# A change to a kernel

A Trainium2 kernel in Tile. Each change is traced through the code before it is run; then its result is given, and at the end why.

## The inputs

From the reference program:

~~~python
D_MODEL = 1024
BATCH = 1
SEQ = 2048
DEPTH = 1
GRID_W = 64
CTX_LEN = 256
NA_HEADS = 8
NA_HEAD_DIM = 64
NA_WIDTH = NA_HEADS * NA_HEAD_DIM
NA_WIN_ROWS = 8
NA_WIN_COLS = 16
RW_HEADS = 8
RW_HEAD_DIM = 64
RW_WIDTH = RW_HEADS * RW_HEAD_DIM
MIX_WIDTH = NA_WIDTH + RW_WIDTH
DECAY_LORA = 64
AAA_LORA = 64
GATE_LORA = 128
RW_PROJ = 3 * RW_WIDTH + 2 * DECAY_LORA + AAA_LORA + GATE_LORA
IN_PROJ = 3 * NA_WIDTH + RW_PROJ
D_FF = -(-8 * D_MODEL // (3 * 256)) * 256
NORM_EPS = 1e-6
RW_GN_EPS = 64e-5
kernel_name = 'hybrid_na_rwkv7_prefix_dit_layer'
_first_inputs = setup_inputs
~~~

The reference program's inputs, by name, type and shape:

~~~text
x: float32 [1, 2048, 1024]
c: float32 [1, 1024]
ctx: float32 [1, 256, 1024]
c_ctx: float32 [1024]
norm1_g: float32 [1, 1024]
norm2_g: float32 [1, 1024]
w_ada: float32 [1, 1024, 6144]
b_ada: float32 [1, 6144]
w_in: float32 [1, 1024, 3392]
na_q_g: float32 [1, 64]
na_k_g: float32 [1, 64]
na_rpb: float32 [1, 8, 15, 31]
rw_mu_prev: float32 [1, 1856]
rw_mu_next: float32 [1, 1856]
rw_w0: float32 [1, 2, 512]
rw_w_up: float32 [1, 2, 64, 512]
rw_a0: float32 [1, 2, 512]
rw_a_up: float32 [1, 2, 64, 512]
rw_g_up: float32 [1, 128, 512]
rw_k_k: float32 [1, 512]
rw_k_a: float32 [1, 512]
rw_r_k: float32 [1, 8, 64]
rw_ln_g: float32 [1, 512]
rw_ln_b: float32 [1, 512]
w_out: float32 [1, 1024, 1024]
ffn_w_in: float32 [1, 1024, 5632]
ffn_w_out: float32 [1, 2816, 1024]
~~~

## The kernel

This version passes the check below. Parts that the changes do not touch are left out, as marked.

~~~python
import math
import math
from contextlib import ExitStack
import numpy as np
import concourse.bass as bass
import concourse.tile as tile
from concourse import mybir
from concourse.masks import make_identity
F32 = mybir.dt.float32
F32R = mybir.dt.float32r
AF = mybir.ActivationFunctionType
ALU = mybir.AluOpType
AX = mybir.AxisListType
PSUM = bass.MemoryType.PSUM
DRAM = bass.MemoryType.DRAM
P = 128
T = 2048
L = 256
# ... lines 19 to 22 left out
HD = 64
# ... lines 24 to 34 left out
def setup(k, ctx, tc, I):
    nc = tc.nc
    k.tc, k.nc, k.I = tc, nc, I
    k.const = ctx.enter_context(tc.tile_pool(name="const", bufs=1))
# ... lines 39 to 41 left out
    k.ident = k.const.tile([P, P], F32, name="ident")
# ... lines 43 to 61 left out
def phase1(k):
    tc, nc, I = k.tc, k.nc, k.I
    with ExitStack() as ctx:
# ... lines 65 to 70 left out
        pt = ctx.enter_context(tc.tile_pool(name="pt", bufs=2, space=PSUM))
# ... lines 72 to 85 left out
        def load_u(b):
            t0, n = blocks[b]
            src = I["x"] if b < 4 else I["ctx"]
# ... lines 89 to 102 left out
        def make_u(b):
            n = blocks[b][1]
            st = 0 if b < 4 else 1
            for kk in range(KD):
# ... lines 107 to 110 left out
                nc.scalar.activation(uf[:, :n], tp[:, :n], AF.Identity, scale=s1[:, st, kk:kk + 1],
                                     bias=b1[:, st, kk:kk + 1])
# ... lines 113 to 116 left out
        for kk in range(KD):
# ... lines 118 to 173 left out
        class CM:
# ... lines 175 to 178 left out
            def block(s, b):
# ... lines 180 to 188 left out
                if s.prev:
                    pb, po, pacc = s.prev
# ... lines 191 to 247 left out
        nc.vector.tensor_scalar(nkk, vcol(k, "kk", 0, 4), -1.0, None, op0=ALU.mult)
# ... lines 249 to 363 left out
        builds = Jobs(load_build, work_build, 1)
        pmod = pm.tile([P, 512], F32, tag="pmod", name="pmod")
        ada_acc = []
        def load_ada(g, kk):
            wt = k.wp.tile([P, 512], F32, tag="w", name="wada2")
            nc.sync.dma_start(out=wt, in_=I["w_ada"][kk * P:(kk + 1) * P, 2048 + g * 512:2560 + g * 512])
# ... lines 370 to 383 left out
        def load_group(c0):
            ws = []
            for i in range(0, KD, 2):
                raw = k.rw.tile([P, 2, 256], F32, tag="raw", name="rawt")
                nc.sync.dma_start(out=raw, in_=w_in[i * P:(i + 2) * P, c0:c0 + 256].rearrange("(k p) c -> p k c", p=P))
                for j in range(2):
                    w = k.wp.tile([P, 2, 256], F32R, tag="w", name="wt")
                    nc.scalar.activation(w[:, 0, :], raw[:, j, :], AF.Copy)
# ... lines 392 to 394 left out
        def group(c0, ws, bs, post, beside=lambda: None):
            for b in bs:
                for j in range(0, blocks[b][1] // P, 2):
# ... lines 398 to 406 left out
                    post(acc, tok0(b) + j * P, c0 % 512)
                    beside()
        def store_grid(dst, pattern, rows, **sizes):
            v = dst[L:TT] if dst.shape[0] == TT else dst
            v = v.rearrange(pattern, **sizes)
            def f(t, c, o):
                for e in range(2):
                    if t < L:
                        nc.sync.dma_start(out=dst[t + e * P:t + (e + 1) * P, c:c + 256], in_=o[:, 256 * e:256 * e + 256])
                        continue
                    r = (t - L) // 64 + 2 * e
                    for i in range(2):
                        nc.sync.dma_start(out=v[(r + i) // rows, (r + i) % rows][..., c:c + 256],
                                          in_=o[64 * i:64 * i + 64, 256 * e:256 * e + 256])
            return f
        def post_copy(store):
            def f(acc, t, c):
                o = k.t2.tile([P, 512], F32, tag="t2", name="cp")
                nc.scalar.activation(o, acc, AF.Copy)
                store(t, c, o)
            return f
        def post_norm(store):
            def f(acc, t, c):
# ... lines 430 to 432 left out
                nc.vector.tensor_reduce(ss, o.rearrange("p (h d) -> p h d", h=8), axis=AX.X, op=ALU.add)
                nc.vector.tensor_scalar(ss, ss, 1.0 / HD, 1e-6, op0=ALU.mult, op1=ALU.add)
                nc.gpsimd.tensor_tensor(ss, ss, mhalf[:, 0:8], op=ALU.pow)
                nc.vector.tensor_tensor(o.rearrange("p (h d) -> p h d", h=8), acc.rearrange("p (h d) -> p h d", h=8),
                                        ss[:, :, None].to_broadcast([P, 8, HD]), op=ALU.mult)
# ... lines 438 to 446 left out
        def ctx_group(c0, post):
            ws = load_group(c0)
            return lambda: group(c0, ws, [4], post)
# ... lines 450 to 467 left out
        def beside():
            count[0] += 1
            if count[0] % 2:
                builds.run(1)
# ... lines 472 to 492 left out
        for hp, (c0, post) in enumerate(((512, p_k), (768, p_k), (1024, p_v), (0, p_q))):
            tile_(key(hp))
            tile_(rec(hp))
            group(c0, load_group(c0), [0, 1, 2, 3], post, beside)
            tile_(val(hp))
        group(256, load_group(256), [0, 1, 2, 3], p_q, beside)
        tile_(CM(*CG))
        run_deferred(True)
        while builds.todo or builds.ready:
            builds.run(1)
        run_deferred(True)
        nc.vector.tensor_tensor(k.modc, pmod[:, 0:32], vcol(k, "bada", 16, 32), op=ALU.add)
        for i_, o in ((0, 0), (1, 24)):
            tp = pt.tile([P, 512], F32, tag="tp", name="gtp")
            nc.tensor.transpose(tp[0:8, 0:P], k.modc[:, o:o + 8], k.ident)
            g8 = sp.tile([8, P], F32, tag="g8", name="g8", bufs=1)
            nc.vector.tensor_copy(g8, tp[0:8, 0:P])
            nc.sync.dma_start(out=k.d_gate[i_:i_ + 1, :].rearrange("o (k p) -> (o k) p", p=P), in_=g8)
# ... lines 511 to 525 stand in the diff
        with ExitStack() as ctx:
            new = lambda n: ctx.enter_context(k.tc.tile_pool(name=n, bufs=1))
            new("gap1").tile([P, GAP[0]], F32, name="gap1")
            s.ab = new("ab2")
            new("gap2").tile([P, GAP[1]], F32, name="gap2")
            s.at = new("at2")
            yield from s.stages()
# ... lines 533 to 577 stand in the diff
            transposes(kr, z[0], 2)
            yield "run", ("ACT", -0.3)
            nc.scalar.activation(kc, z[0][:, 0:L], AF.Copy)
# ... lines 581 to 587 stand in the diff
                n1, n2 = 2 * S.nk, 2 * S.nk + 4
                sg = at.tile([P, 12, P], F32, tag="sg", name="sg")
                nc.sync.dma_start(out=sg[:, 0:n1], in_=k.d_k[L + 256 * S.g0:L + 256 * (S.g0 + S.nk), cs].rearrange(
                    "(j p) n -> p j n", p=P))
                nc.sync.dma_start(out=sg[:, n1:n2],
# ... lines 593 to 601 stand in the diff
                    yield "run", ("PE", 0.44)
                    transposes(sg[:, i:n1], z[0], min(4, n1 - i))
                    yield "run", ("ACT", -0.52)
                    nc.scalar.activation(S.ks[:, i * P:min(i + 4, n1) * P], z[0][:, 0:min(4, n1 - i) * P], AF.Copy)
                    yield "put", z[0]
                z = []
# ... lines 608 to 676 stand in the diff
        for n in range(64):
            m, b = divmod(n, 4)
            yield "wait", ("operands", m)
            S, at = s.stage[m], s.ab
            nk = S.nk
# ... lines 682 to 705 stand in the diff
NU = 17
SHIFT = 1
NS = 18
def setup2(k):
# ... lines 710 to 716 stand in the diff
    banks = [(0.0, b) for b in banks]
    live = [[0.0, i, g, next(g), 0.0] for i, g in enumerate(streams)]
    while live:
        best, moved = None, False
        for e in list(live):
            while e[3] is not None and e[3][0] != "run":
                op, *args = e[3]
                if op == "post":
                    when[args[0]] = e[0]
                elif op == "put":
                    banks.extend((max(e[0], e[4]), b) for b in args)
                elif op == "get" and len(banks) >= args[1]:
                    banks.sort(key=lambda b: b[0])
                    for t, b in banks[:args[1]]:
                        e[0] = max(e[0], t)
                        args[0].append(b)
                    del banks[:args[1]]
                elif op == "wait" and all(v in when for v in args):
                    e[0] = max([e[0]] + [when[v] for v in args])
                else:
                    break
                e[3] = next(e[2], None)
                moved = True
            if e[3] is None:
                live.remove(e)
            elif e[3][0] == "run":
                key = (max(e[0], free.get(e[3][1][0], 0.0)), e[0] + LATE[e[1]], e[1])
                if best is None or key < best[0]:
                    best = (key, e)
        if best is None:
            assert moved or not live, [e[3] for e in live]
            continue
        e = best[1]
        t0 = e[0]
        for eng, us in e[3][1:]:
            t = max(t0, free.get(eng, 0.0)) if eng != "DMA" else t0
            if eng != "DMA":
                free[eng] = t + abs(us)
            e[4] = t + abs(us) + HOP
            if us > 0:
                e[0] = max(e[0], t + us + HOP)
        e[3] = next(e[2], None)
def phase2(k):
    tc, nc, I = k.tc, k.nc, k.I
    with ExitStack() as ctx:
# ... lines 762 to 768 left out
        ps = [ctx.enter_context(tc.tile_pool(name=f"ps{i}", bufs=1, space=PSUM)) for i in range(8)]
        banks = [ps[4 + i].tile([P, 512], F32, name=f"bank{i}") for i in range(2)]
        pch = [ps[6 + g].tile([P, 2, 4, 64], F32, name=f"pch{g}") for g in range(2)]
        H = (slice(0, 64), slice(64, 128))
# ... lines 773 to 776 left out
        for hf in range(2):
            for dd in range(2):
                for h in range(2):
                    isk = hf != h
                    for m, v in ((0, maskI[H[hf], h, dd]), (1, maskS[H[hf], dd])):
                        if m and not isk:
                            continue
                        base, row, col = 0, -1, 1
                        if dd and isk:
                            base, row = base - 63, 1
                        if dd and not m:
                            base, col = base + 63, -1
                        nc.gpsimd.affine_select(out=v, in_=v, compare_op=ALU.is_gt if m else ALU.is_ge, fill=0.0,
                                                base=base, pattern=[[col, 64]], channel_multiplier=row)
# ... lines 791 to 799 left out
        def builds(w):
            for s in range(NS):
                for hp in (w, w + 2):
                    yield from build(s, hp, w)
        def build(s, hp, w):
            G, j0 = s // 2, 4 * (s % 2)
            u = units[(4 * s + hp + SHIFT) % NU]
            if G > 1:
                yield "wait", ("chain", 2 * G - 3, 0), ("chain", 2 * G - 3, 1)
            if 4 * s + hp >= NU:
                yield "wait", ("chain", (4 * s + hp - NU) // 4, (4 * s + hp - NU) % 4 // 2)
# ... lines 811 to 814 left out
            src = k.d_b[hp, s]
            for h in range(2):
                if s > 1:
                    nc.sync.dma_start(out=u.ga[H[h], h:3:2 - h], in_=src[H[h], 0:512].rearrange(
                        "p (x j t) -> p x j t", x=2, j=4))
                else:
                    nc.sync.dma_start(out=u.ga[H[h], h], in_=src[H[h], 0:256].rearrange("p (j t) -> p j t", j=4))
            bk = bp.tile([P, 4, 128], F32, tag=f"bk{w}", name="bk", bufs=2)
            nc.sync.dma_start(out=bk, in_=src[:, 512:1024].rearrange("p (j t) -> p j t", j=4))
            yield "run", ("DMA", 3.0)
            N = 128 if s > 1 else 64
            for h in range(2):
                z = []
                yield "get", z, 1
                yield "run", ("PE", 1.0)
                gp = z[0].rearrange("p (j t) -> p j t", j=4)
                for j in range(4):
                    nc.tensor.matmul(gp[:, j, 0:N], bk[H[h], j], u.ga[H[h], h:3:2 - h, j, :] if s > 1 else
                                     u.ga[H[h], h, j, :], start=True, stop=True)
                yield "run", ("ACT", -0.43), ("DVE", -0.34)
                ko = H[1 - h]
                for i in range(2):
                    p0 = slice(64 * h + 32 * i, 64 * h + 32 * i + 32)
                    nc.scalar.activation(lx[p0, hp, j0:j0 + 4, 0:64 - 32 * i], gp[p0, :, 32 * i:64], AF.Copy)
                dc = "p (d c) t -> p d c t"
                nc.vector.tensor_tensor(u.ga[ko, h].rearrange(dc, d=2), gp[ko, :, 0:64].rearrange(dc, d=2),
                                        maskS[ko, :, None, :].to_broadcast([64, 2, 2, 64]), op=ALU.mult)
                if s > 1:
                    yield "run", ("DVE", -0.34)
                    nc.vector.tensor_tensor(u.gb[:, h].rearrange(dc, d=2), gp[:, :, 64:128].rearrange(dc, d=2),
                                            maskI[:, h, :, None, :].to_broadcast([P, 2, 2, 64]), op=ALU.mult)
                yield "put", z[0]
            yield "post", ("built", s, hp)
        def lates(g):
            for m in range(2 * NS):
                s, c = divmod(m, 2)
                if m > 1:
                    yield "wait", ("chunk", m - 2, g)
                bk = bl.tile([P, 2, 2, P], F32, tag="bkl", name="bkl")
                for q in range(2):
                    nc.sync.dma_start(out=bk[:, q], in_=k.d_b[2 * g + q, s, :, 512:1024].rearrange(
                        "p (d c x) -> c p d x", d=2, c=2)[c])
                yield "run", ("DMA", 3.0)
                z = []
                yield "get", z, 1
                yield "run", ("PE", 0.45)
                for q in range(2):
                    for dd in range(2):
                        nc.tensor.transpose(z[0][:, (2 * q + dd) * P:(2 * q + dd + 1) * P], bk[:, q, dd], k.ident)
                tt = TT_[m, g] = tp.tile([P, 2, 2, P], F32, tag=f"tt{g}", name="tt", bufs=2)
                yield "run", ("ACT", -0.52)
                nc.scalar.activation(tt.rearrange("p q d x -> p (q d x)"), z[0], AF.Copy)
                yield "put", z[0]
                yield "post", ("late", m, g)
        def inverses():
            for s in range(NS // 2):
                yield ("wait",) + tuple(("built", 2 * s + e, hp) for e in range(2) for hp in range(4))
# ... lines 872 to 892 left out
                for q in range(4, 32, 4):
                    m, n = q, 32 - q
                    yield "run", ("DVE", 0.2 + 9 * m * n / 960)
                    tv = tmp[:, :4 * m * n].rearrange("p (a b c) -> p a b c", a=m, c=4)
                    rv = red[:, :m * n].rearrange("p (a b) -> p a b", a=m)
                    nc.vector.tensor_tensor(tv, x[:, 0:m, None, q:q + 4].to_broadcast([P, m, n, 4]),
                                            x[:, q:q + 4, q:32].rearrange("p c b -> p b c")[:, None].to_broadcast(
                                                [P, m, n, 4]), op=ALU.mult)
                    nc.vector.tensor_reduce(rv, tv, axis=AX.X, op=ALU.add)
                    nc.vector.tensor_tensor(x[:, 0:m, q:32], x[:, 0:m, q:32], rv, op=ALU.add)
                yield "run", ("DVE", 2.4)
# ... lines 904 to 908 left out
                for h in range(2):
                    p0 = slice(64 * h + 32, 64 * h + 64)
                    for i in range(2):
                        nc.scalar.activation(lx[p0, 2 * i:2 * i + 2, :, 32:64], lx[p0, 2 * i:2 * i + 2, :, 0:32], AF.Copy)
                    nc.gpsimd.memset(lx[p0, :, :, 0:32], 0.0)
                fs = cp.tile([P, 32, 32], F32, tag="lu", name="fs")
                for i in range(2):
# ... lines 916 to 918 left out
                    yield "run", ("PE", 0.7)
# ... lines 920 to 927 left out
                    yield "run", ("PE", 1.0)
# ... lines 929 to 936 left out
                    yield "post", ("inv", s, 2 * i)
                    yield "post", ("inv", s, 2 * i + 1)
        def load_v(m):
            s, c = divmod(m, 2)
            zv = ZV[m] = ch.tile([P, 2, 2, 256], F32, tag="zv", name="zv", bufs=2)
            for h in range(2):
                for dd in range(2):
                    t0 = toks(s)[dd] + 64 * (1 - c if dd else c)
                    nc.sync.dma_start(out=zv[H[1 - h], h, dd, :], in_=k.d_vs[t0:t0 + 64, 256 * h:256 * h + 256])
        def store_y(m):
            s, c = divmod(m, 2)
            zv = ZV.pop(m)
            for h in range(2):
                for dd in range(2):
                    t0 = toks(s)[dd] + 64 * (1 - c if dd else c) - L
                    nc.sync.dma_start(out=k.d_y[dd][t0:t0 + 64, 256 * h:256 * h + 256], in_=zv[H[h], h, dd, :])
        def chains(g):
            z = ch.tile([P, 2, 2, 64], F32, tag=f"z{g}", name="z0", bufs=2)
            nc.gpsimd.memset(z, 0.0)
            if g:
                load_v(0)
                yield "post", ("values", 0)
            yield "run", ("DMA", 2.2)
            for s in range(NS):
                yield "wait", ("inv", s // 2, 2 * g + 1)
                us = [U.pop((s, 2 * g + q)) for q in range(2)]
                for c in range(2):
                    m = 2 * s + c
                    yield "wait", ("values", m), ("late", m, g)
                    if g and m + 1 < 2 * NS:
                        load_v(m + 1)
                        yield "post", ("values", m + 1)
                    z = yield from chain(s, c, g, z, us)
                    yield "post", ("chunk", m, g)
                yield "post", ("chain", s, g)
        dq = [(dd, q) for dd in range(2) for q in range(2)]
        kept = []
        def chain(s, c, g, z, us):
            lx, j0 = LX[s // 2], 4 * (s % 2)
            zv = ZV[2 * s + c]
            tt = TT_.pop((2 * s + c, g))
            rp, up_ = pch[g][:, 0], pch[g][:, 1]
            gs = slice(P * g, P * g + P)
            def slot(h, dd, q):
                return zv[:, h, dd, P * g + 64 * q:P * g + 64 * q + 64]
            def keep():
                for h, copy in ((0, nc.scalar.copy), (1, nc.vector.tensor_copy)):
                    copy(zv[H[h], h, :, gs], up_[H[h]].rearrange("p (d q) n -> p d (q n)", d=2))
            yield "run", ("ACT", 0.27), ("DVE", 0.2)
            nc.scalar.activation(zv[H[0], 0, :, gs], z[H[0]].rearrange("p d q n -> p d (q n)"), AF.Copy)
            nc.vector.tensor_copy(zv[H[1], 1, :, gs], z[H[1]].rearrange("p d q n -> p d (q n)"))
            yield "run", ("PE", 0.57)
            for i, (dd, q) in enumerate(dq):
                for h in range(2):
                    nc.tensor.matmul(rp[H[h], i, :], us[q].ga[:, h, 2 * dd + c, :], slot(h, dd, q),
# ... lines 992 to 994 left out
            nc.scalar.activation(rs, rp, AF.Copy)
            yield "run", ("PE", 0.57)
            for i, (dd, q) in enumerate(dq):
                for h in range(2):
                    nc.tensor.matmul(up_[H[h], i, :], lx[H[h], 2 * g + q, j0 + 2 * dd + c, :], rs[H[h], i, :],
                                     start=True, stop=True)
            yield "run", ("ACT", 0.27), ("DVE", 0.33)
            keep()
            yield "run", ("PE", 0.57)
            for i, (dd, q) in enumerate(dq):
                for h in range(2):
                    nc.tensor.matmul(rp[H[h], i, :], tt[:, q, dd, H[h]], slot(h, dd, q),
                                     start=True, stop=True)
            yield "run", ("DVE", 0.34)
# ... lines 1009 to 1011 left out
            if s > 1:
                yield "run", ("PE", -1.15)
                for i, (dd, q) in enumerate(dq):
                    for h in range(2):
                        nc.tensor.matmul(up_[H[h], i, :], us[q].ga[H[h], 2, 2 * dd + c, :], z[H[h], dd, q, :],
                                         start=True, stop=False)
                    for h in range(2):
                        nc.tensor.matmul(up_[H[h], i, :], us[q].gb[:, h, 2 * dd + c, :], slot(h, dd, q),
                                         start=False, stop=True)
            yield "run", ("DVE", 0.34)
            nc.vector.tensor_tensor(z2v, z2v, k.pc[:, s, g, c, :, None].to_broadcast([P, 4, 64]), op=ALU.mult)
            if s > 1:
                yield "run", ("ACT", -0.54)
                for h in range(2):
                    nc.scalar.copy(zv[H[h], h, :, gs], up_[H[h]].rearrange("p (d q) n -> p d (q n)", d=2))
                kept.append(2 * s + c)
                if kept.count(2 * s + c) == 2:
                    store_y(2 * s + c)
            return z2
        at = Attention(k, ps[:4])
        prepare = at.prepare()
        ahead = next(prepare)
# ... lines 1034 to 1041 stand in the diff
class TimeMixOutput:
    def __init__(s, k, ctx):
        tc, nc, I = k.tc, k.nc, k.I
        s.k = k
        cp = ctx.enter_context(tc.tile_pool(name="cp3", bufs=1))
        s.ld = ctx.enter_context(tc.tile_pool(name="ld3", bufs=2))
        s.pg = ctx.enter_context(tc.tile_pool(name="pg3", bufs=1, space=PSUM))
        s.gup, s.lng, s.lnb = (cp.tile([P, 512], F32, name=n) for n in ("gup", "lng", "lnb"))
        for h in range(2):
            for t_, src in ((s.gup, I["g_up"]), (s.lng, I["rows"][0:1, :].to_broadcast([P, 512])),
                            (s.lnb, I["rows"][1:2, :].to_broadcast([P, 512]))):
                nc.sync.dma_start(out=t_[:, 256 * h:256 * h + 256].rearrange("p (g n) -> p g n", n=HD),
                                  in_=src.rearrange("p (g h n) -> p h g n", h=2, n=HD)[:, h])
    def tile(s, y, j):
        k, nc = s.k, s.k.nc
        heads = lambda t_: t_.rearrange("p (h n) -> p h n", h=8)
        t = j * P
        y1 = s.ld.tile([P, 512], F32, tag="y1", name="y1")
        v = s.ld.tile([P, 512], F32, tag="v", name="v")
        gd = s.ld.tile([P, P], F32, tag="gd", name="gd")
        nc.sync.dma_start(out=y, in_=k.d_y[0][t:t + P, :])
        nc.sync.dma_start(out=y1, in_=k.d_y[1][t:t + P, :])
        nc.sync.dma_start(out=v, in_=k.d_vs[L + t:L + t + P, :])
        nc.sync.dma_start(out=gd, in_=k.d_gd[:, t:t + P])
        g = s.pg.tile([P, 512], F32, tag="g", name="g")
        nc.tensor.matmul(g, gd, s.gup, start=True, stop=True)
        nc.gpsimd.tensor_tensor(y, y, y1, op=ALU.add)
        mu = s.ld.tile([P, 8], F32, tag="mu", name="mu")
        nc.vector.tensor_reduce(mu, heads(y), axis=AX.X, op=ALU.add)
        nc.vector.tensor_scalar(mu, mu, -1.0 / HD, None, op0=ALU.mult)
        nc.vector.tensor_tensor(heads(y), heads(y), mu[:, :, None].to_broadcast([P, 8, HD]), op=ALU.add)
        nc.scalar.activation(y1, y, AF.Square)
        va = s.ld.tile([P, 8], F32, tag="va", name="va")
        nc.vector.tensor_reduce(va, heads(y1), axis=AX.X, op=ALU.add)
        nc.vector.tensor_scalar(va, va, 1.0 / HD, 64e-5, op0=ALU.mult, op1=ALU.add)
        nc.gpsimd.tensor_tensor(va, va, k.mhalf[:, 0:8], op=ALU.pow)
        nc.vector.tensor_tensor(heads(y), heads(y), va[:, :, None].to_broadcast([P, 8, HD]), op=ALU.mult)
        nc.gpsimd.tensor_tensor(heads(v), heads(v), k.bon[:, j, :, None].to_broadcast([P, 8, HD]), op=ALU.mult)
        nc.gpsimd.tensor_tensor(v, v, s.lnb, op=ALU.add)
        nc.vector.tensor_tensor(y, y, s.lng, op=ALU.mult)
        nc.vector.tensor_tensor(y, y, v, op=ALU.add)
        nc.vector.tensor_tensor(y, y, g, op=ALU.mult)
def phase4(k):
    tc, nc, I = k.tc, k.nc, k.I
    out = I["out"]
    with ExitStack() as ctx:
# ... lines 1088 to 1090 left out
        pt = ctx.enter_context(tc.tile_pool(name="pt5", bufs=2, space=PSUM))
        dr = ctx.enter_context(tc.tile_pool(name="dr5", bufs=1, space=DRAM))
        def gate(pool, i):
            g = pool.tile([P, D], F32, name=f"gate{i}")
            nc.sync.dma_start(out=g, in_=k.d_gate[i:i + 1, :].to_broadcast([P, D]))
# ... lines 1096 to 1099 left out
        d_h1 = dr.tile([T, D], F32, name="d_h1")
        d_u = dr.tile([16, 2, P, 4, P], F32, name="d_u")
        rs = cp.tile([P, 16], F32, name="rs2")
        w_out = I["w_out"]
        sub, add = ALU.subtract, ALU.add
        def split(hl, v, eng):
            nc.scalar.activation(hl[0], v, AF.Copy)
# ... lines 1107 to 1115 left out
        def make_u(u, b, i, tile2):
            j0, nt = BLOCKS[b]
            c = slice(i * P, i * P + P)
# ... lines 1119 to 1138 left out
        def load_w1(p, g):
            raw = []
            c0 = g * DFF + p * 256
            for hf in range(2):
                r = w1r.tile([P, 4, 256], F32, tag="raw1", name="raw1")
                nc.sync.dma_start(out=r, in_=I["w1"][512 * hf:512 * hf + 512, c0:c0 + 256].rearrange(
# ... lines 1145 to 1148 left out
        with ExitStack() as c2:
# ... lines 1150 to 1157 left out
            for kk in range(KD):
                w = wp[KD - 1 - kk].tile([P, 2, D], F32R, name=f"wo{kk}")
                raw = w1r.tile([P, D], F32, tag="raw1", name="raw")
                if kk < 4:
                    nc.sync.dma_start(out=raw, in_=w_out[kk * P:(kk + 1) * P, :])
                else:
                    for i in range(2):
                        r0 = 512 + 256 * (kk % 2) + 128 * i + 64 * ((kk - 4) // 2)
                        nc.sync.dma_start(out=raw[64 * i:64 * i + 64, :], in_=w_out[r0:r0 + 64, :])
# ... lines 1167 to 1175 left out
            def prepared(mx):
                mh = ml_.tile([P, KD, P], F32R, tag="mh", name="mh")
                ml = ml_.tile([P, KD, P], F32R, tag="ml", name="ml")
                for hf in range(2):
                    tp = pt.tile([P, 4, P], F32, tag="tp", name="mtp")
                    for i in range(4):
                        kk = 4 * hf + i
                        nc.tensor.transpose(tp[:, i, :], mx[:, kk * P:(kk + 1) * P], k.ident)
# ... lines 1184 to 1186 left out
            def norm2(xn, j):
                for hf in range(2):
# ... lines 1189 to 1193 left out
                    for i in range(4):
                        kk = 4 * hf + i
                        nc.scalar.activation(uf[:, i, :], tp[:, i, :], AF.Identity, scale=s2[:, kk:kk + 1],
                                             bias=b2[:, kk:kk + 1])
# ... lines 1198 to 1239 left out
        with ExitStack() as c2:
# ... lines 1241 to 1251 left out
            def combinations(raw):
# ... lines 1253 to 1255 left out
                for i in range(7):
# ... lines 1257 to 1262 left out
                    hl = [w1p.tile([P, 4, P], F32R, tag="w1", name="w1") for _ in range(2)]
                    split(hl, (a11, a12, s[1], s[0], a21, a12, a22)[i], nc.vector if i in (1, 4, 6) else nc.gpsimd)
                    yield hl
            def whole(u, p, g, use):
                raw = first.pop(0) if first else load_w1(p, g)
                for f in range(2):
                    acc = bank()
                    q = 0
                    for hf in range(2):
                        hl = [w1p.tile([P, 4, P], F32R, tag="w1", name="w1") for _ in range(2)]
# ... lines 1273 to 1280 left out
            def hidden(u, n, p, g, use):
                raw = first.pop(0) if first else load_w1(p, g)
# ... lines 1283 to 1285 left out
                for i, w in enumerate(combinations(raw)):
# ... lines 1287 to 1293 left out
                    if i == 0:
                        c = t_()
                        nc.scalar.activation(c, acc, AF.Copy)
# ... lines 1297 to 1316 left out
            for bi, (j0, nt) in enumerate(BLOCKS):
# ... lines 1318 to 1320 left out
                for pi, np_ in enumerate(PARTS):
                    fh, fl = (fp.tile([P, 4, 768], F32R, tag=t_, name=t_) for t_ in ("fh", "fl"))
                    end = pi == len(PARTS) - 1
                    for q in range(np_):
                        silu = {}
                        def gated(f, t, v):
                            th = silu[f, t] = tp2.tile([P, 384], F32, tag="t", name="th")[:, 0:n]
                            nc.scalar.activation(th, v, AF.Tanh, scale=0.5)
                            nc.vector.scalar_tensor_tensor(th, th, 1.0, v, op0=add, op1=ALU.mult)
                        def raised(f, t, v):
                            th, o = silu[f, t], slice(n * t, n * t + n)
# ... lines 1332 to 1347 left out
                    for m in range(2):
                        o = slice(m * 512, (m + 1) * 512)
                        w2 = []
                        for f in range(2 * np_):
# ... lines 1352 to 1354 left out
                            nc.sync.dma_start(out=raw, in_=I["w2"][r0:r0 + P, o])
# ... lines 1356 to 1358 left out
                        for j in range(nt):
                            acc = bank()
                            ts = slice(j * P, (j + 1) * P)
# ... lines 1362 to 1374 left out
def pack(i):
    f = np.float32
    l0 = {n: (v if n in ("x", "c", "ctx", "c_ctx") else np.asarray(v)[0]) for n, v in i.items()}
    l0 = {n: np.ascontiguousarray(v) for n, v in l0.items()}
    def cols(v):
        v = np.asarray(v).reshape(-1)
        n = -(-v.size // 128)
        o = np.zeros(n * 128, v.dtype)
        o[:v.size] = v
        return o.reshape(n, 128).T
    def mu(v):
        return np.concatenate([cols(v[0:512]), cols(v[512:1024]), cols(v[1536:1664]), cols(v[1664:1728]),
                               cols(v[1728:1856]), cols(v[1024:1536])], 1)
    rk = np.zeros((128, 4, 2), l0["rw_r_k"].dtype)
    for h in range(8):
        rk[(h % 2) * 64:(h % 2) * 64 + 64, h // 2, h % 2] = l0["rw_r_k"][h]
    dup = lambda v: np.concatenate([v, v])[:, None]
    pvec = np.concatenate([cols(l0["norm1_g"]), cols(l0["norm2_g"]), cols(l0["b_ada"]), cols(l0["c"]),
                           cols(l0["c_ctx"]), mu(l0["rw_mu_prev"]), mu(l0["rw_mu_next"]), cols(l0["rw_w0"]),
                           cols(l0["rw_a0"]), cols(l0["rw_k_k"]), cols(l0["rw_k_a"]), rk.reshape(128, 8),
                           dup(l0["na_q_g"]), dup(l0["na_k_g"])], 1)
# ... lines 1396 to 1427 stand in the diff
        setup(k, ctx, tc, I)
        setup2(k)
        phase1(k)
        with tc.tile_pool(name="mid", bufs=1) as k.mid:
            phase2(k)
            phase4(k)
def kernel(**inputs):
    import concourse.bacc as bacc
    from concourse.bass_utils import run_bass_kernel_spmd
    arrays = pack({n: np.asarray(v) for n, v in inputs.items()})
    nc = bacc.Bacc("TRN2", target_bir_lowering=False, num_devices=1)
    feeds, aps = {}, {}
    for n, a in arrays.items():
        a = np.ascontiguousarray(a)
        feeds[f"in_{n}_dram"] = a
        aps[n] = nc.dram_tensor(f"in_{n}_dram", a.shape, mybir.dt.from_np(a.dtype), kind="ExternalInput").ap()
    aps["out"] = nc.dram_tensor("out_0_dram", (T, D), F32, kind="ExternalOutput").ap()
    with tile.TileContext(nc, schedule_with_timeline_sim=True) as tc:
        tile_layer(tc, aps)
    r = run_bass_kernel_spmd(nc, [feeds], core_ids=[0])
    return r.results[0]["out_0_dram"].reshape(1, T, D)
~~~

## The check

Each version is built for the chip and then run in the instruction-level simulator with its race detector on. The run must end, and the outputs must be finite and agree with the reference within bounds. A version can fail by a data race, a semaphore race, a deadlock, NaN or inf, wrong values, a read of memory that it has not written, or a refusal by the build. The simulator fills memory that was never written with NaN and refuses most reads of bytes that still belong to an earlier tile. Tile gives a tile its slot at its first write; tiles of one tag take their slots in the order in which the code first writes them, while other ready work may be reordered; a deadlock over slots is found when the kernel is built. The race detector takes semaphore waits and drains, with what follows from them, as order. Queue order serves between TensorE's matmuls and transposes, except in the row-tile case below; on another engine it does not order a compute instruction's write after an earlier compute instruction's read, whatever the distance. It also counts as data races, when nothing orders them, two engines on one PSUM bank and 32-partition quadrant, reads included; two matmuls from different row tiles of one tiling mode into one bank and quadrant; and two Pool instructions in which different Q7 cores both read or both write the same 16 partitions, the cores being counted from each operand's start partition. A wait on an engine's compute instruction covers its earlier compute instructions. Most reads of SBUF or PSUM bytes last written under another tensor's name are refused, padding included.

## Change 1, to the kernel above

~~~diff
--- before.py
+++ after.py
@@ -511,15 +511,13 @@
         group(1280, load_group(1280), [0, 1, 2, 3], p_v)
 KR0, NR, KC0 = (0, 4, 12, 20), (12, 16, 16, 12), (0, 8, 24, 32)
 RT, CT = (0, 1, 1, 2), (0, 1, 1, 2)
-RR0, RC0 = (4, 0, 0), (16, 8, 0)
 GAP = 154, 510
 class Attention:
     def __init__(s, k, psum):
         s.k = k
         s.stage, s.probs = {}, {}
         s.sw = [psum[h].tile([P, 512], F32, name=f"sw{h}") for h in range(2)]
-        sx, po = (psum[2 + i].tile([P, 512], F32, name=n) for i, n in enumerate(("sx", "po")))
-        s.sx = [sx[:, L * h:L * h + L] for h in range(2)]
+        s.sx, po = (psum[2 + i].tile([P, 512], F32, name=n) for i, n in enumerate(("sx", "po")))
         s.po = [po[:, P * i:P * i + P] for i in range(4)]
     def prepare(s):
         k, nc, I = s.k, s.k.nc, s.k.I
@@ -533,45 +531,21 @@
             yield "wait", ("outputs",)
     def stages(s):
         k, at, nc, I = s.k, s.at, s.k.nc, s.k.I
-        H = slice(0, 64), slice(64, 128)
         gs = at.tile([P, 1], F32, name="gs")
         nc.vector.scalar_tensor_tensor(gs, vcol(k, "qg"), HD ** -0.5, vcol(k, "kg"), op0=ALU.mult, op1=ALU.mult)
-        s.mk = at.tile([P, 2048], F32R, name="mk")
-        for o in (0, 1024):
-            am = at.tile([P, 1024], F32, tag="sg", name="am")
-            nc.sync.dma_start(out=am, in_=I["amask"][:, o:o + 1024])
-            nc.vector.tensor_copy(s.mk[:, o:o + 1024], am)
-        qz = [[at.tile([P, 512], F32, name=f"qz{i}{h}") for h in range(2)] for i in range(2)]
-        for i in range(2):
-            for h in range(2):
-                nc.gpsimd.memset(qz[i][h][H[1 - h]], 0.0)
         def transposes(src, tp, n):
             for j in range(n):
                 nc.tensor.transpose(tp[:, j * P:(j + 1) * P], src[:, j, :], k.ident)
         for hp in range(4):
             cs = slice(hp * P, (hp + 1) * P)
-            if hp:
-                yield "wait", ("stage", 4 * hp - 2, 0), ("stage", 4 * hp - 2, 1)
-            er = at.tile([P, 2, 48, 16], F32, tag="sg", name="er")
-            for h in range(2):
-                base = I["rpb"][2 * hp + h:2 * hp + h + 1]
-                for dr in range(8):
-                    src = bass.AP(base.tensor, base.offset + 24 + 1 + dr, [[24, 16], [24, 48], [1, 16]])
-                    nc.sync.dma_start(out=er[16 * dr:16 * dr + 16, h], in_=src)
-            if hp:
-                yield "wait", ("stage", 4 * hp - 1, 0), ("stage", 4 * hp - 1, 1), ("products", 16 * hp - 1)
-            yield "run", ("DMA", 3.0)
-            es = at.tile([P, 2, 4, 48, 4], F32, tag="es", name="es")
-            for h in range(2):
-                yield "run", ("Pool", 1.9)
-                for g in range(4):
-                    nc.gpsimd.tensor_copy(es[:, h, g], er[:, h, ::-1, ::-1][:, :, 4 * g:4 * g + 4])
-            vc = at.tile([P, 2, P], F32, tag="vc", name="vc")
+            if hp > 1:
+                yield "wait", ("stage", 4 * hp - 5), ("products", 16 * hp - 17)
+            vc = at.tile([P, 2, P], F32, tag="vc", name="vc", bufs=2)
             nc.sync.dma_start(out=vc, in_=k.d_v[0:L, cs].rearrange("(j p) n -> p j n", p=P))
             kr = at.tile([P, 2, P], F32, tag="sg", name="kr")
             nc.sync.dma_start(out=kr, in_=k.d_k[0:L, cs].rearrange("(j p) n -> p j n", p=P))
             yield "run", ("DMA", 3.0)
-            kc = at.tile([P, L], F32, tag="kc", name="kc")
+            kc = at.tile([P, L], F32, tag="kc", name="kc", bufs=2)
             z = []
             yield "get", z, 1
             yield "run", ("PE", 0.22)
@@ -581,7 +555,7 @@
             yield "put", z[0]
             for a in range(4):
                 S = K()
-                S.a, S.cs, S.es, S.vc, S.kc = a, cs, es, vc, kc
+                S.a, S.hp, S.cs, S.vc, S.kc = a, hp, cs, vc, kc
                 m = 4 * hp + a
                 S.nk = NR[a] // 4
                 S.g0 = KR0[a] // 4
@@ -593,9 +567,9 @@
                                   in_=k.d_q[512 * a:512 * a + 512, cs].rearrange("(b p) n -> p b n", p=P))
                 yield "run", ("DMA", 3.0)
                 if m > 1:
-                    yield "wait", ("stage", m - 2, 0), ("stage", m - 2, 1)
+                    yield "wait", ("stage", m - 2)
                 S.ks = at.tile([P, 1024], F32, tag="ks", name="ks", bufs=2)
-                S.qz = qz[m % 2]
+                S.q = at.tile([P, 512], F32, tag="q", name="q", bufs=2)
                 for i in range(0, n1, 4):
                     z = []
                     yield "get", z, 1
@@ -608,69 +582,87 @@
                 yield "get", z, 1
                 yield "run", ("PE", 0.44)
                 transposes(sg[:, n1:n2], z[0], 4)
-                yield "run", ("DVE", -1.2)
-                for h in range(2):
-                    nc.vector.tensor_scalar(S.qz[h][H[h]], z[0][H[h]], gs[H[h]], None, op0=ALU.mult)
+                yield "run", ("DVE", -0.7)
+                nc.vector.tensor_scalar(S.q, z[0], gs, None, op0=ALU.mult)
                 yield "put", z[0]
                 s.stage[m] = S
                 yield "post", ("operands", m)
-    def head(s, h):
+    def tiles(s):
         k, nc = s.k, s.k.nc
-        sw, sx = s.sw[h], s.sx[h]
-        def window(S, b):
+        sw, sx = s.sw, s.sx
+        H = slice(0, 64), slice(64, 128)
+        sxh = [sx[:, L * h:L * h + L] for h in range(2)]
+        def scores(S, b):
             W = 128 * S.nk
-            yield "run", ("PE", -0.0021 * W)
+            yield "run", ("PE", -0.0018 * (W + 256))
             kk = S.ks.rearrange("p (g c) -> p g c", c=256)[:, 0:S.nk, 4 * KC0[b]:4 * KC0[b] + P]
-            nc.tensor.matmul(sw[:, 0:W].rearrange("p (g c) -> p g c", c=P), S.qz[h][:, b * P:(b + 1) * P], kk,
-                             start=True, stop=False)
-            n = 3 * RT[S.a] + CT[b]
-            nc.tensor.matmul(sw[:, 0:W], s.mk[:, n % 4 * P:n % 4 * P + P], s.mk[:, 512 + n // 4 * 512:][:, 0:W],
-                             start=False, stop=True)
-        def context(S, b):
-            yield "run", ("PE", -0.43)
-            nc.tensor.matmul(sx, S.qz[h][:, b * P:(b + 1) * P], S.kc, start=True, stop=True)
+            for h, win in ((0, 1), (1, 0), (1, 1), (0, 0)):
+                q = S.q[H[h], b * P:(b + 1) * P]
+                if win:
+                    nc.tensor.matmul(sw[h][:, 0:W].rearrange("p (g c) -> p g c", c=P), q, kk[H[h]], start=True, stop=True)
+                else:
+                    nc.tensor.matmul(sxh[h], q, S.kc[H[h]], start=True, stop=True)
+        kinds = [(hp, a, c) for hp in range(4) for a in range(4) for c in range(3)]
+        bias = {}
+        def load_bias():
+            if kinds:
+                hp, a, c = i = kinds.pop(0)
+                W = 32 * NR[a]
+                bias[i] = s.at.tile([P, 2, 512], F32, tag="es", name="es", bufs=3)
+                nc.sync.dma_start(out=bias[i][:, :, 0:W], in_=k.I["rpb"][hp, RT[a], c][:, :, 0:W])
         for m in range(16):
             yield "wait", ("operands", m)
+            if not m:
+                load_bias()
+                load_bias()
             S, at = s.stage[m], s.ab
-            r, nk = RT[S.a], S.nk
+            nk = S.nk
             W = 128 * nk
-            yield from window(S, 0)
-            yield from context(S, 0)
+            yield from scores(S, 0)
             for b in range(4):
                 n = 4 * m + b
+                if b != 2:
+                    load_bias()
+                es = bias[S.hp, S.a, CT[b]]
                 if n > 1:
                     yield "wait", ("products", n - 2)
-                st = at.tile([P, 6], F32, tag=f"st{h}", name="st", bufs=3)
-                pr = at.tile([P, 6, P], F32, tag="pr", name="pr", bufs=4)
-                pT, pr = pr, pr.rearrange("p j c -> p (j c)")
-                c = RC0[CT[b]]
-                yield "run", ("DVE", 0.6 + W / 960)
-                nc.vector.tensor_reduce(st[:, 1:2], sx, axis=AX.X, op=ALU.max)
-                e = S.es[:, h, RR0[r] // 4:RR0[r] // 4 + nk, c:c + 32, :].rearrange("p g c r -> p g (c r)")
-                nc.vector.tensor_tensor_reduce(out=pr[:, 0:W].rearrange("p (g c) -> p g c", c=P),
-                                               in0=sw[:, 0:W].rearrange("p (g c) -> p g c", c=P), in1=e, scale=1.0,
-                                               scalar=-3.0e38, op0=ALU.add, op1=ALU.max, accum_out=st[:, 0:1])
-                nc.vector.tensor_scalar(st[:, 2:3], st[:, 0:1], st[:, 1:2], -1.0, op0=ALU.max, op1=ALU.mult)
-                yield "run", ("ACT", 0.58 + 0.00083 * W)
-                nc.scalar.activation(pr[:, 512:768], sx, AF.Exp, bias=st[:, 2:3], accum_out=st[:, 3:4])
-                nc.scalar.activation(pr[:, 0:W], pr[:, 0:W], AF.Exp, bias=st[:, 2:3], accum_out=st[:, 4:5])
-                yield "run", ("PE", 0.11 * (nk + 2))
-                for j in range(2):
-                    nc.tensor.transpose(sx[:, j * P:(j + 1) * P], pr[:, 512 + j * P:512 + (j + 1) * P], k.ident)
-                for j in range(nk):
-                    nc.tensor.transpose(sw[:, j * P:(j + 1) * P], pr[:, j * P:(j + 1) * P], k.ident)
-                yield "run", ("ACT", 0.4 + 0.00083 * W)
-                nc.scalar.activation(pT[:, 4:6, :].rearrange("p a b -> p (a b)"), sx, AF.Copy)
-                nc.scalar.activation(pT[:, 0:nk, :].rearrange("p a b -> p (a b)"), sw[:, 0:W], AF.Copy)
+                st = at.tile([P, 6, 2], F32, tag="st", name="st", bufs=3)
+                pr = at.tile([P, 2, 6, P], F32, tag="pr", name="pr", bufs=2)
+                yield "run", ("DVE", 0.6)
+                nc.vector.tensor_reduce(st[:, 1], sx.rearrange("p (h n) -> p h n", h=2), axis=AX.X, op=ALU.max)
+                p_ = [pr[:, h].rearrange("p j c -> p (j c)") for h in range(2)]
+                for h in range(2):
+                    yield "run", ("DVE", -0.35 - W / 960)
+                    nc.vector.tensor_tensor_reduce(out=p_[h][:, 0:W], in0=sw[h][:, 0:W], in1=es[:, h, 0:W], scale=1.0,
+                                                   scalar=-3.0e38, op0=ALU.add, op1=ALU.max, accum_out=st[:, 0, h:h + 1])
+                    nc.vector.tensor_scalar(st[:, 2, h:h + 1], st[:, 0, h:h + 1], st[:, 1, h:h + 1], -1.0, op0=ALU.max,
+                                            op1=ALU.mult)
+                for h in range(2):
+                    yield "run", ("ACT", 0.58 + 0.00083 * W)
+                    nc.scalar.activation(p_[h][:, 512:768], sxh[h], AF.Exp, bias=st[:, 2, h:h + 1],
+                                         accum_out=st[:, 3, h:h + 1])
+                    nc.scalar.activation(p_[h][:, 0:W], p_[h][:, 0:W], AF.Exp, bias=st[:, 2, h:h + 1],
+                                         accum_out=st[:, 4, h:h + 1])
+                yield "run", ("PE", 0.22 * (nk + 2))
+                for h in range(2):
+                    for j in range(2):
+                        nc.tensor.transpose(sxh[h][:, j * P:(j + 1) * P], pr[:, h, 4 + j], k.ident)
+                for h in range(2):
+                    for j in range(nk):
+                        nc.tensor.transpose(sw[h][:, j * P:(j + 1) * P], pr[:, h, j], k.ident)
+                yield "run", ("ACT", 0.6 + 0.0017 * W)
+                nc.scalar.activation(pr[:, :, 4:6].rearrange("p h a b -> p h (a b)"),
+                                     sx.rearrange("p (h n) -> p h n", h=2), AF.Copy)
+                for h in range(2):
+                    nc.scalar.activation(p_[h][:, 0:W], sw[h][:, 0:W], AF.Copy)
                 if b < 3:
-                    yield from window(S, b + 1)
-                    yield from context(S, b + 1)
+                    yield from scores(S, b + 1)
                 yield "run", ("DVE", -0.25)
-                nc.vector.tensor_tensor(st[:, 5:6], st[:, 3:4], st[:, 4:5], op=ALU.add)
-                nc.vector.reciprocal(st[:, 5:6], st[:, 5:6])
-                s.probs[n, h] = pT, st
-                yield "post", ("probs", n, h)
-            yield "post", ("stage", m, h)
+                nc.vector.tensor_tensor(st[:, 5], st[:, 3], st[:, 4], op=ALU.add)
+                nc.vector.reciprocal(st[:, 5], st[:, 5])
+                s.probs[n] = pr, st
+                yield "post", ("probs", n)
+            yield "post", ("stage", m)
     def products(s):
         k, nc = s.k, s.k.nc
         H = slice(0, 64), slice(64, 128)
@@ -682,24 +674,24 @@
             vw = at.tile([P, 4, P], F32, tag="vw", name="vw", bufs=2)
             nc.sync.dma_start(out=vw[:, 0:nk, :], in_=k.d_v[L:TT, S.cs].rearrange("(g p) n -> p g n", p=256)
                               [4 * KC0[b]:4 * KC0[b] + P, S.g0:S.g0 + nk])
-            yield "wait", ("probs", n, 0), ("probs", n, 1)
-            pT, st = zip(*(s.probs.pop((n, h)) for h in range(2)))
+            yield "wait", ("probs", n)
+            pT, st = s.probs.pop(n)
             po, pt = s.po[n % 2], s.po[2 + n % 2]
             yield "run", ("PE", 0.215 * (2 + nk))
             for j in range(2 + nk):
                 for h in range(2):
                     v = S.vc[:, j, H[h]] if j < 2 else vw[:, j - 2, H[h]]
-                    nc.tensor.matmul(po[H[h]], v, pT[h][:, (j + 4) % 6, :], start=j == 0, stop=j == nk + 1)
+                    nc.tensor.matmul(po[H[h]], v, pT[:, h, (j + 4) % 6, :], start=j == 0, stop=j == nk + 1)
             yield "post", ("products", n)
             yield "run", ("ACT", 0.2)
             oT = at.tile([P, P], F32, tag="oT", name="oT", bufs=2)
             nc.scalar.activation(oT, po, AF.Copy)
             yield "run", ("PE", 0.11)
             nc.tensor.transpose(pt, oT, k.ident)
-            yield "run", ("DVE", -0.4)
+            yield "run", ("DVE", -0.25)
             ot = at.tile([P, P], F32, tag="ot", name="ot", bufs=2)
-            for h in range(2):
-                nc.vector.tensor_scalar(ot[:, H[h]], pt[:, H[h]], st[h][:, 5:6], None, op0=ALU.mult)
+            nc.vector.tensor_tensor(ot.rearrange("p (h n) -> p h n", h=2), pt.rearrange("p (h n) -> p h n", h=2),
+                                    st[:, 5, :, None].to_broadcast([P, 2, HD]), op=ALU.mult)
             dst = k.d_mix[:, S.cs].rearrange("(a r b c) n -> a b r c n", a=4, r=8, b=4)[S.a, b]
             nc.sync.dma_start(out=dst, in_=ot)
         yield "post", ("outputs",)
@@ -710,7 +702,7 @@
     d = k.dram
     k.d_y = [d.tile([T, 512], F32, name=f"d_y{i}") for i in range(2)]
     k.d_mix = d.tile([T, 512], F32, name="d_mix")
-LATE = (60, 60, 60, -10, -10, 0, 0, 0, 60, 60, 0)
+LATE = (60, 60, 60, -10, -10, 0, 0, 0, 60, 0)
 HOP = 0.3
 def emit(banks, *streams):
     free, when = {}, {}
@@ -1034,8 +1026,8 @@
         def prepare_all():
             yield ahead
             yield from prepare
-        emit(banks, chains(0), inverses(), chains(1), lates(0), lates(1), builds(0), builds(1), at.products(), at.head(0),
-             at.head(1), prepare_all())
+        emit(banks, chains(0), inverses(), chains(1), lates(0), lates(1), builds(0), builds(1), at.products(), at.tiles(),
+             prepare_all())
 ORDER = 7, 8, 6, 9, 5, 10, 4, 11, 3, 12, 2, 13, 1, 14, 0, 15
 BLOCKS = (0, 4), (4, 6), (10, 6)
 PARTS = (1, 2, 2, 2, 2, 2)
@@ -1396,32 +1388,24 @@
     rows = np.stack([l0["rw_ln_g"], l0["rw_ln_b"]])
     return {"x": l0["x"][0], "ctx": l0["ctx"][0], "pvec": np.ascontiguousarray(pvec), "rows": rows,
             "w_ada": l0["w_ada"], "w_in": l0["w_in"], "w_up": l0["rw_w_up"], "a_up": l0["rw_a_up"],
-            "g_up": l0["rw_g_up"], "rpb": pad_rpb(l0["na_rpb"]), "amask": attention_masks(), "w_out": l0["w_out"], "w1": l0["ffn_w_in"],
+            "g_up": l0["rw_g_up"], "rpb": attention_bias(l0["na_rpb"]),
+            "w_out": l0["w_out"], "w1": l0["ffn_w_in"],
             "w2": l0["ffn_w_out"]}
-def attention_masks():
-    q = np.arange(128)
-    out = np.zeros((4, 32, 4 * 128 + 3 * 512), np.float32)
-    for i in range(4):
-        out[i, 0:8, 128 * i:128 * i + 128] = np.arange(8)[:, None] == q // 16
-        out[i, 8:24, 128 * i:128 * i + 128] = np.arange(16)[:, None] == q % 16
-    for r, a in enumerate((0, 1, 3)):
-        n = (12, 16, 16, 12)[a]
-        s = np.clip(8 * a + np.arange(8) - 4, 0, 24)[:, None]
-        kr = (0, 4, 12, 20)[a] + np.arange(n)
-        rows = ((kr < s) | (kr >= s + 8)).reshape(8, n // 4, 1, 4)
-        for c, b in enumerate((0, 1, 3)):
-            s = np.clip(16 * b + np.arange(16) - 8, 0, 48)[:, None]
-            kc = (0, 8, 24, 32)[b] + np.arange(32)
-            cols = ((kc < s) | (kc >= s + 16)).reshape(16, 1, 32, 1)
-            i, o = (3 * r + c) % 4, 512 + (3 * r + c) // 4 * 512
-            for x, y in ((slice(0, 8), rows), (slice(8, 24), cols)):
-                v = np.broadcast_to(y, (y.shape[0], n // 4, 32, 4)).reshape(y.shape[0], 32 * n)
-                out[i, x, o:o + 32 * n] = v * np.float32(-1e30)
-    return out.reshape(128, -1)
-def pad_rpb(r):
-    o = np.zeros((8, 24, 64), r.dtype)
-    o[:, 4:19, 16:47] = r
-    return np.ascontiguousarray(o[:, ::-1, ::-1].transpose(0, 2, 1))
+def attention_bias(r):
+    o = np.zeros((4, 3, 3, P, 2, 512), np.float32)
+    qr, qc = (v[:, None, None, None] for v in np.divmod(np.arange(P), 16))
+    for i, a in enumerate((0, 1, 3)):
+        n = NR[a]
+        for j, b in enumerate((0, 1, 3)):
+            y, x = 8 * a + qr, 16 * b + qc
+            g, c, e = np.ogrid[0:n // 4, 0:32, 0:4]
+            ky, kx = KR0[a] + 4 * g + e, KC0[b] + c
+            sy, sx = np.clip(y - 4, 0, 24), np.clip(x - 8, 0, 48)
+            near = (ky >= sy) & (ky < sy + 8) & (kx >= sx) & (kx < sx + 16)
+            v = r[:, np.where(near, ky - y + 7, 0), np.where(near, kx - x + 15, 0)]
+            v = np.where(near, v, np.float32(-1e30)).reshape(4, 2, P, 32 * n)
+            o[:, i, j, :, :, 0:32 * n] = v.transpose(0, 2, 1, 3)
+    return o
 def tile_layer(tc, I):
     with ExitStack() as ctx:
         k = K()
~~~

### Trace

1. The diff, hunk by hunk.
- `__init__`: `RR0, RC0` go; `s.sx` becomes the whole [P, 512] PSUM tile, one bank.
- `stages`: `mk`, `am`, `qz` with its memsets, `er`, `es` and two waits go; `vc`, `kc` get `bufs=2` behind a wait for `hp > 1`.
- `S.hp` added; `S.q` [P, 512], tag `q`, `bufs=2`, replaces `qz`; one `tensor_scalar` over all partitions.
- `head(h)` becomes one stream `tiles`: `scores` uses 64-partition operands; bias arrives by DMA in tag `es`, `bufs=3`; `st` [P, 6, 2], `pr` [P, 2, 6, P], `bufs=2`.
- `products`: one `probs` key, `pT[:, h, ...]`, one broadcast `tensor_tensor`.
- `LATE` has 10 entries; `emit` gets 10 streams.
- `pack`: `attention_bias` replaces the masks and `pad_rpb`.

2. The operands in `scores`. Before, `S.qz[h][:, b * P:(b + 1) * P]` spanned 128 partitions with the other head zeroed, so each matmul used the full array rows. Now `q = S.q[H[h], b * P:(b + 1) * P]`, with `kk[H[h]]` or `S.kc[H[h]]` as moving operand. K is 64, M is 128. The Trainium skill, "TensorE: Matmul & The Clock Gate", states that the row of the tile position follows the operands' start partition. So h=0 is row tile 0, h=1 is row tile 64, in the same tiling mode. Outputs are 384 or 512 columns (window) and 256 (context), each within a bank.

3. The order `((0, 1), (1, 0), (1, 1), (0, 0))` for m=0, b=0, W=384:
- first: row tile 0 writes `sw[0][:, 0:384]`, bank of `psum[0]`;
- second: row tile 64 writes `sxh[1]` = `sx[:, 256:512]`, bank of `psum[2]`;
- third: row tile 64 writes `sw[1][:, 0:384]`, bank of `psum[1]`;
- fourth: row tile 0 writes `sxh[0]` = `sx[:, 0:256]`, bank of `psum[2]`.
The second and fourth write one bank, all four quadrants, from different row tiles.

4. Does anything order the second matmul before the fourth? They touch disjoint columns of one tile, and neither reads what the other writes. No other engine's instruction is traced between them, since the four follow a single `yield`. The fourth's waits concern `S.q`, `S.kc` and earlier readers of `sx`; none is a wait on the second's completion. Tile gives two TensorE instructions on one bank queue order only, and the check does not accept queue order across row tiles. The third matmul sits between them in the code, but an intervening instruction is neither a semaphore wait nor a drain. The Trainium skill, "PSUM — Partial Sum Buffer", says different row tiles may not access one bank together and that software must synchronise them. The old code shared this bank between heads too, but with full-row matmuls. The pair is an unordered bank conflict, on the first `scores` call and on all 64.

5. Neighbours of `scores` on TensorE. Before it, for b ≥ 1, stand the transposes into `sxh` and `sw`, then ScalarE copies out; the new matmuls overwrite what those copies read, so Tile puts a wait there. `sw[0]` sees only row tile 0 and `sw[1]` only row tile 64. All four carry `start=True, stop=True`; the fourth clears the bank's written-bits, yet the data of `sxh[1]` stays and nothing accumulates on it. Values are unharmed by the flags.

6. Is there a build refusal that comes earlier? Slots of `es`. `kinds` has 48 entries, three per stage. Two loads at m=0, then one at b=0, 1, 3. Stage 0: b=0 loads entry 2 and reads entry 0; b=1 loads entry 3 into a slot freed by entry 0, whose readers were traced at b=0, and reads entry 1; b=2 reads entry 1; b=3 loads entry 4, freed by entry 1, and reads entry 2. Stage m enters with 3m and 3m+1 loaded. Stage 15: b=0 loads entry 47, later calls find `kinds` empty. Three live at most against `bufs=3`, each release traced before the next load, so there is no cycle. The key `bias[S.hp, S.a, CT[b]]` always exists. The DMA writes `[:, :, 0:W]` with `W = 32 * NR[a]` = 128·nk, and the read is `es[:, h, 0:W]`: the same bytes.

7. Slots of `vc`, `kc`, `q`. For hp=2 the wait is on stage 3 and products 15, the last readers of hp=0's `kc` and `vc`; hp=3 gives stage 7 and products 31. `q` of stage m is allocated after `("stage", m - 2)`. The removed waits guarded `es`, `er` and the single-buffered `vc`, `kc`; the new wait covers the latter two. `pr` for n is allocated after `("products", n - 2)`, which follows the matmuls reading it. `st` with three slots needs the multiply of n−3, traced before products n−2 is posted. All keys waited on are posted under the new names, and `LATE` matches ten streams.

8. Space per partition in `at2`. Removed: `mk` 8192 B, `qz` 8192 B, `es` 6144 B, total 22528 B. Added: `q` 4096 B, `es` 12288 B, second `vc` and `kc` 2048 B, total 18432 B. It shrinks by 4096 B; `sg` stays 6144 B. In `ab2`, `pr` is 2 × 6144 B against 4 × 3072 B. `GAP` is unchanged while `at2` shrinks; its purpose lies in lines left out.

9. New operands. `tensor_tensor_reduce` has one PSUM input (`sw[h]`); the final `tensor_tensor` has one (`pt`) with `st[:, 5, :, None]` from SBUF. `st[:, 1]` is written by the reduce, rows 0, 2, 3, 4 per head, row 5 after both heads. For nk=3, slot j=3 of `pr` is never written, and `(j + 4) % 6` for j=0..4 gives 4, 5, 0, 1, 2, so it is never read. VectorE and ScalarE accesses to `sx` lie in one tile and are serialised by Tile.

10. Values. Key columns in `kk` run g, then column c, then row e: 4 rows per column, matching `np.ogrid[0:n // 4, 0:32, 0:4]`. Queries are `divmod(p, 16)`, as in the old masks. Offsets `ky - y + 7` lie in 0..14 and `kx - x + 15` in 0..30 where `near`. a=2 uses the a=1 table: y − KR0 starts at 4 in both and no clip acts (y−4 reaches 19 at most). b=2 against b=1: x − KC0 starts at 8 in both, x−8 reaches 39. Heads reshape as (hp, h). The −1e30 plus a score stays finite and its exp gives 0.

11. Weighing. Slots, space, operand legality and indices close, so the build is expected to succeed and the values to be right. One fault stands: the two context matmuls of `scores`, from row tiles 64 and 0, into the single bank of `sx`, with only queue order between them. It is structural and appears at m=0, b=0. The remaining doubt is whether the scheduler happens to place a wait or drain between the pair on every one of 64 calls, which the printed lines do not ask for. The race detector is expected to report a PSUM bank conflict.

Verdict before the run: it fails with a data race (chance of passing: 12 in 100).

### Result

The version failed with a data race.

~~~text
PsumBankConflict: PSUM bank conflict (core 0): PE WRITE(sx_9783) and the earlier PE WRITE(sx_9783) both use PSUM bank 2, partitions 0-31, and nothing orders them: the earlier instruction is PE instruction #4895 and engine PE is only synchronized with PE instructions through #4887. PSUM collision: two Tensor Engine matmuls from different row tiles (stationary operands at SBUF partitions 64 and 0, tiling mode 64x128) write the same PSUM bank quadrant (partitions 0-127 and 0-127) without ordering. The PE array runs different row tiles of one tiling mode concurrently; on trn2 this is NRT error 1004 (PSUM_COLLISION) at 4 or more fp32 columns per matmul and silently wrong sums at 1-2 columns.
Prior Instruction I-9972 :  PE Matmult out=[dt.float32@sx_9783_set+256:[[512, 128], [1, 256]]] in=[dt.float32@kc_9829_set+16384:[[256, 64], [1, 256]], dt.float32@q_9891_set+32768:[[512, 64], [1, 128]]] start_tensor_calc=True stop_tensor_calc=True tile_size=(64, 128) tile_position=(64, 0) 
Current Instruction I-9974 :  PE Matmult out=[dt.float32@sx_9783_set:[[512, 128], [1, 256]]] in=[dt.float32@kc_9829_set:[[256, 64], [1, 256]], dt.float32@q_9891_set:[[512, 64], [1, 128]]] start_tensor_calc=True stop_tensor_calc=True tile_size=(64, 128) tile_position=(0, 0)  update:S[PE_49]+=3
~~~

## Trying a fix

Step 4 found it: I-9972, row tile 64, and I-9974, row tile 0, write `sx_9783` in bank 2; PE instruction #4895 precedes, but synchronization reaches only #4887. All banks are taken, so one full-row context matmul over a zero-padded `kc` must fill `sx`.

~~~diff
--- before.py
+++ after.py
@@ -546,5 +546,6 @@
             nc.sync.dma_start(out=kr, in_=k.d_k[0:L, cs].rearrange("(j p) n -> p j n", p=P))
             yield "run", ("DMA", 3.0)
-            kc = at.tile([P, L], F32, tag="kc", name="kc", bufs=2)
+            kc = at.tile([P, 2 * L], F32, tag="kc", name="kc", bufs=2)
+            nc.gpsimd.memset(kc, 0.0)
             z = []
             yield "get", z, 1
@@ -552,5 +553,6 @@
             transposes(kr, z[0], 2)
             yield "run", ("ACT", -0.3)
-            nc.scalar.activation(kc, z[0][:, 0:L], AF.Copy)
+            for h in range(2):
+                nc.scalar.activation(kc[64 * h:64 * h + 64, L * h:L * h + L], z[0][64 * h:64 * h + 64, 0:L], AF.Copy)
             yield "put", z[0]
             for a in range(4):
@@ -597,10 +599,8 @@
             yield "run", ("PE", -0.0018 * (W + 256))
             kk = S.ks.rearrange("p (g c) -> p g c", c=256)[:, 0:S.nk, 4 * KC0[b]:4 * KC0[b] + P]
-            for h, win in ((0, 1), (1, 0), (1, 1), (0, 0)):
-                q = S.q[H[h], b * P:(b + 1) * P]
-                if win:
-                    nc.tensor.matmul(sw[h][:, 0:W].rearrange("p (g c) -> p g c", c=P), q, kk[H[h]], start=True, stop=True)
-                else:
-                    nc.tensor.matmul(sxh[h], q, S.kc[H[h]], start=True, stop=True)
+            for h in range(2):
+                nc.tensor.matmul(sw[h][:, 0:W].rearrange("p (g c) -> p g c", c=P), S.q[H[h], b * P:(b + 1) * P],
+                                 kk[H[h]], start=True, stop=True)
+            nc.tensor.matmul(sx, S.q[:, b * P:(b + 1) * P], S.kc, start=True, stop=True)
         kinds = [(hp, a, c) for hp in range(4) for a in range(4) for c in range(3)]
         bias = {}
~~~

Only one full-row matmul now fills `sx`, with 512 columns in one bank; the zeros keep the heads apart, and each window bank still sees one row tile. Two `kc` buffers grow by 2048 B together, so `at2` remains 2048 B below its size before change 1. The memset starts at partition 0, and the existing stage wait guards slot reuse. The risk is a fault that the first report hid, or a dependence on the unchanged `GAP`. Chance of passing: 83 in 100.

The patched version passed the check.

The run confirms that the patch cures the named pair; it was not run on a chip. It gives up separate row tiles for the heads' context matmuls, not for the windows. "must" is false: a wait between the two context matmuls would serve, and another split of `sx` and `po` over their two banks might. "Only one full-row matmul now fills `sx`" and "still sees one row tile" hold within `scores`: full-row transposes also write `sx` and `sw`. No hunk ran alone.

## Why change 1 failed

The deciding rule comes from the message and from the Trainium skill, "PSUM — Partial Sum Buffer", which agree: different row tiles of one tiling mode must not write one bank and 32-partition quadrant at once, and software has to order them. The kernel before the change also shared `sx`, but `qz` spanned 128 partitions, so no row tiles arose. A run on a chip could fail too: the message gives PSUM_COLLISION for such writes at 4 or more fp32 columns, and these write 256.

The trace in hindsight. Steps 2 to 4 decided it. Recounting found one step put too broadly: step 5's claim on `sw` holds for the matmuls of `scores` alone, since the transposes also write `sw[1]`, with 128-partition operands; the verdict does not rest on it. Step 8 could not weigh `GAP`, and the key layout in step 10 rested on the old mask's shape, as `store_grid`'s patterns are left out. The result settles the doubt of step 11: at least one call had no wait between the pair. The message's `q` offsets, 32768 = 64 × 512 and 0, leave nothing for `b * P`, so b=0 is shown; m is not named, so m=0 is only likely, and a conflict on all 64 calls is not shown. The patched version leaves `es`, the pool tags, `GAP` and `attention_bias` untouched and passed, which supports steps 6, 7 and 10. No second fault was named.

To carry over. When a change narrows matmul operands from 128 partitions to slices that start at different partitions, such as 0 and 64, list the PSUM bank and the 32-partition quadrants each matmul writes. Outputs from different row tiles of one tiling mode need separate banks, separate quadrants, or a wait or drain between them; disjoint columns are not enough.
